# A change to a kernel

A Trainium2 kernel in Tile. Each change is traced through the code before it is run; then its result is given, and at the end why.

## The inputs

From the reference program:

~~~python
D_MODEL = 1024
BATCH = 1
SEQ = 512
DEPTH = 2
GRID_W = 64
CTX_LEN = 256
HEAD_DIM = 64
ROPE_BASE = 10000.0
EPS = 1e-6
NEG_INF = -1e30
ATTN_SCALE = HEAD_DIM ** -0.5
Q_BLOCK = 128
CHUNK = 128
A_GROUPS = 4
A_GROUP_DIM = 128
A_WIDTH = A_GROUPS * A_GROUP_DIM
B_HEADS = 4
B_QK_WIDTH = 2 * B_HEADS * HEAD_DIM
B_V_DIM = 2 * HEAD_DIM
B_V_WIDTH = B_HEADS * B_V_DIM
KV_START = 2 * A_WIDTH + B_QK_WIDTH
EVEN_IN = 2 * A_WIDTH + 2 * B_QK_WIDTH + B_V_WIDTH
EVEN_OUT = A_WIDTH + B_V_WIDTH
C_HEADS = 16
C_KV_HEADS = 4
C_GROUP = C_HEADS // C_KV_HEADS
WINDOW = 128
C_Q_WIDTH = C_HEADS * HEAD_DIM
C_KV_WIDTH = C_KV_HEADS * HEAD_DIM
C_IN = C_Q_WIDTH + 2 * C_KV_WIDTH
FFN_HIDDEN = ((8 * D_MODEL + 3 * 256 - 1) // (3 * 256)) * 256
N_EVEN = (DEPTH + 1) // 2
N_ODD = DEPTH // 2
N_MIXERS = 2
EXPAND = 2
D_INNER = EXPAND * D_MODEL
HG_HEAD_DIM = 128
HG_HEADS = D_INNER // HG_HEAD_DIM
HG_CHUNK = 32
N_HG_LAYERS = (DEPTH + 1) // 2
MLA_NOPE_DIM = 128
MLA_ROPE_DIM = 64
def setup_inputs(seed=0):
    out = dict(first_inputs(seed))
    for name, value in second_inputs(seed + 1).items():
        if name != "x":
            out[name + "_2"] = value
    return out
def setup_inputs(seed=0):
    import zlib
    import numpy as np
    out = dict(_drawn_inputs(seed))
    spreads = {}
    factors = {'norm1_g': 8.0,
     'norm2_g': 6.494,
     'sgu_b': 3.498,
     'diff_lq1': 200.0,
     'diff_lk1': 4.092,
     'diff_lq2': 4.177,
     'diff_subln_g': 8.0,
     'odd_sink': 8.0,
     'final_g': 2.7,
     'mla_qa_norm_2': 3.384,
     'ada_b_2': 3.043}
    for name, (base, spread) in spreads.items():
        noise = np.random.default_rng([zlib.crc32(name.encode()), seed]).standard_normal(out[name].shape)
        drawn = base * np.exp(spread * noise) if base else spread * noise
        out[name] = __import__('jax').numpy.asarray(drawn.astype(out[name].dtype))
    for name, factor in factors.items():
        out[name] = (out[name] * factor).astype(out[name].dtype)
    return out
~~~

## The kernel

This version passes the check below. Parts that the changes do not touch are left out, as marked.

~~~python
import math
from collections import deque
from contextlib import ExitStack
import numpy as np
import concourse.bass as bass
import concourse.tile as tile
from concourse import mybir
from concourse._compat import with_exitstack
F32 = mybir.dt.float32
F32R = mybir.dt.float32r
I32 = mybir.dt.int32
AF = mybir.ActivationFunctionType
# ... lines 13 to 15 left out
TL, TC = 512, 256
T = TL + TC
KD = D // 128
# ... lines 19 to 43 left out
class Norm:
    def __init__(self, groups):
        self.groups = groups
        self.acts = None
        self.hi = [0] * len(groups)
        self.lo = [0] * len(groups)
        self.stats = 0
class Kern:
    def __init__(self, tc, A, ctx):
        self.tc, self.A, self.nc = tc, A, tc.nc
        self.n = 0
        self.t = 0.0
        self.cp = ctx.enter_context(tc.tile_pool(name="cp", bufs=1))
        self.wp = ctx.enter_context(tc.tile_pool(name="wp", bufs=3))
        self.hp = ctx.enter_context(tc.tile_pool(name="hp", bufs=8))
        self.np = ctx.enter_context(tc.tile_pool(name="np", bufs=1))
        self.pp = ctx.enter_context(tc.tile_pool(name="pp", bufs=1, space=bass.MemoryType.PSUM))
        self.dp = ctx.enter_context(tc.tile_pool(name="dp", bufs=1, space=bass.MemoryType.DRAM))
        self.sb = None
        self.rp = tc.tile_pool(name="rp", bufs=1, side="right")
        self.rpool = self.rp.__enter__()
        self.cap = {"pj": 4, "sc": 4}
        self.live = {}
        self.banks = deque(range(8))
        self.own, self.cur = {}, None
        self.wq, self.wraw, self.wsp = deque(), deque(), deque()
        self.sides = []
        self.adone = [0, 0, 0, 0]
        self.hold = False
    def phase(self, name, **bufs):
        self.bufs = bufs
        return self.tc.tile_pool(name=name, bufs=1, reuse_waits="tile")
# ... lines 76 to 78 left out
    def tg(self, tag, shape, dt=F32, name=None):
        return self.sb.tile(shape, dt, tag=tag, bufs=self.bufs[tag], name=self.nm(name or tag))
    def t3(self, shape, dt=F32, name="t"):
        return self.tg("t3", shape, dt, name)
    def t2(self, shape, dt=F32, name="t2"):
        return self.tg("t2", shape, dt, name)
    def t6(self, shape, dt=F32, name="t6"):
        return self.tg("t6", shape, dt, name)
    def th(self, shape, dt=F32, name="h"):
        return self.hp.tile(shape, dt, tag="h", bufs=8, name=self.nm(name))
    def ac(self, shape=None, dt=F32, name="ac"):
        return self.np.tile(shape or [128, 2 * T], dt, tag="ac", bufs=8, name=self.nm(name))
    def ps(self, shape, tag="pj", key=None):
        b = self.banks.popleft()
        self.own.setdefault((key or self.cur, tag), deque()).append(b)
        return self.pp.tile(shape, F32, tag=f"b{b}", bufs=1, name=self.nm(tag))
# ... lines 95 to 100 left out
    def const(self, shape, name, dt=F32):
        return self.cp.tile(shape, dt, tag=name, name=name)
    def run(self, streams, filler=None, limit=3):
        pending, active = deque(streams), []
        fill = [filler, 0.0, None] if filler is not None else None
        while pending or active:
            self.background()
            while pending and len(active) < limit:
                active.append([pending.popleft(), self.t, None])
            for s in active:
                if s[2] is not None and s[2]():
                    s[2] = None
            pick = next((s for s in active if s[2] is None and s[1] <= self.t), None)
            if pick is None and fill is not None:
                if fill[2] is not None and fill[2]():
                    fill[2] = None
                if fill[2] is None and fill[1] <= self.t:
                    pick = fill
            if pick is None:
                cand = [s[1] for s in active + ([fill] if fill else []) + self.sides if s[2] is None]
                assert cand, "all streams wait"
                self.t = max(self.t, min(cand))
                self.background(True)
                continue
            w = self.step(pick)
            if w is StopIteration:
                if pick is fill:
                    fill = None
                else:
                    active.remove(pick)
            elif callable(w):
                pick[2] = w
            else:
                pick[1] = self.t + (w or 0.0)
        if fill is not None:
            self.run([fill[0]])
    def step(self, s):
        cur, self.cur = self.cur, id(s[0])
# ... lines 139 to 144 left out
    def side(self, gen):
        self.sides.append([gen, 0.0, None, 0.0])
# ... lines 147 to 161 left out
    def drain(self, gen):
# ... lines 163 to 167 left out
    def give(self, tag, n, key=None):
# ... lines 169 to 173 left out
    def until(cond):
        while not cond():
            yield cond
# ... lines 177 to 219 left out
    def split(self, x, shape, hi=None, lo=None, name="x"):
        if hi is None:
            hi = self.t3(shape, F32R, name + "h")
        if lo is None:
            lo = self.t3(shape, F32R, name + "l")
        self.nc.scalar.copy(hi, x)
        self.nc.vector.tensor_tensor(out=lo, in0=x, in1=hi.bitcast(F32), op=ALU.subtract)
        return hi, lo
    def want(self, *srcs):
        self.wq.extend(srcs)
    def _ahead(self, nraw, nsp):
# ... lines 231 to 236 left out
        while self.wraw and len(self.wsp) < nsp:
            src, v = self.wraw.popleft()
            a, b = src.shape[1:]
            hi = self.wp.tile([128, 1024], F32R, tag="wh", bufs=3, name=self.nm("wh"))[:, :a * b].rearrange("p (a b) -> p a b", b=b)
            lo = self.wp.tile([128, 1024], F32R, tag="wl", bufs=3, name=self.nm("wl"))[:, :a * b].rearrange("p (a b) -> p a b", b=b)
# ... lines 242 to 244 left out
    def weight(self, src):
        if not self.wsp:
            self._ahead(3, 1)
        got, hi, lo = self.wsp.popleft()
# ... lines 249 to 255 left out
    def proj(self, srcs, acts, evac, cols=BOTH):
# ... lines 257 to 260 left out
        for src in srcs:
            hi, lo = self.weight(src)
# ... lines 263 to 304 left out
    def proj_tok(self, srcs, acts, evac):
# ... lines 306 to 308 left out
        for t in range(6):
# ... lines 310 to 312 left out
            for k in range(8):
                ah, al = acts[k]
                hi, lo = ws[k // 4]
# ... lines 316 to 366 left out
    def norm(self, h, groups, l, gname, sc, sh, avail=None, gate=None, alloc=None, pre=None):
        nc = self.nc
        nm = Norm(groups)
        box = {}
        def consts():
            if "g" not in box:
                box["g"] = self.gain(gname, self.mod[l][:, 8 * sc:8 * sc + 8, :])
                box["sh"] = self.mod[l][:, 8 * sh:8 * sh + 8, :]
                if pre is not None:
                    gp = box["gp"] = self.const([128, 8, 1], self.nm("gp"))
                    nc.vector.tensor_tensor(out=gp, in0=box["g"][:, :, 0:1], in1=pre.unsqueeze(2), op=ALU.mult)
            return box["g"], box["sh"]
        def group(gi):
# ... lines 380 to 383 left out
            yield from self.until(lambda: nm.stats == gi)
            accs = [[], []] if two else [[]]
            for k in range(KD):
                if avail is not None:
                    yield from self.until(lambda: avail(gi, k))
# ... lines 389 to 399 left out
            if two:
                rs.append(self.rtile(n // 128))
# ... lines 402 to 408 left out
            if gate is not None:
                yield from self.until(gate)
            yield from self.until(lambda: self.adone[l] >= 8 * max(sc, sh) + 8)
# ... lines 412 to 416 left out
            gv = box["gp"][:, :, 0] if two else g[:, :, v]
            tp = [self.ps([128, n], "sc") for _ in range(2)]
            def low(k):
                hi, lo = (self.av(a, c0, c1) for a in nm.acts[k])
                nc.vector.scalar_tensor_tensor(out=lo, in0=tp[k % 2], scalar=shv[:, k, v:v + 1], in1=hi.bitcast(F32), op0=ALU.add, op1=ALU.subtract)
                nm.lo[gi] = k + 1
            for k in range(KD):
# ... lines 424 to 428 left out
                nm.hi[gi] = k + 1
# ... lines 430 to 444 left out
        for gi in range(len(groups)):
            self.side(group(gi))
# ... lines 447 to 454 left out
    def ada(self, first):
# ... lines 456 to 460 left out
        def load():
# ... lines 462 to 469 left out
            raws.append(raw)
# ... lines 471 to 473 left out
        for u in range(first, last):
# ... lines 475 to 478 left out
            yield from self.until(lambda: not self.hold)
# ... lines 480 to 495 left out
            nc.vector.tensor_reduce(out=o, in_=pt.rearrange("p m (j v) -> p m v j", v=32)[:, :, 0:2, :], axis=AX.X, op=ALU.add)
            bo, _ = SMALL[f"ada_b{l}"]
            b = self.small[:, bo + m:bo + m + 2].unsqueeze(2).to_broadcast([128, 2, 2])
            nc.vector.tensor_tensor(out=o, in0=o, in1=b, op=ALU.add)
# ... lines 500 to 503 left out
    def need(self, l, n):
        def wait():
            yield lambda: self.adone[l] >= n
        self.run([wait()])
    def gain(self, name, sc):
        g = self.const([128, 8, 2], self.nm("gain"))
        gb = self.sm(name).unsqueeze(2).to_broadcast([128, 8, 2])
# ... lines 511 to 525 stand in the diff
                v = 0 if c1 <= TL else 1
                self.nc.vector.scalar_tensor_tensor(out=h[k][:, c0:c1], in0=p, scalar=gate[:, k, v:v + 1], in1=h[k][:, c0:c1], op0=ALU.mult, op1=ALU.add)
        return evac
    def out_proj(self, w, acts, evac, groups, count):
        for gi, g in enumerate(groups):
            for k in range(KD):
                yield from self.proj(w(k), acts, evac(k, g), (g,))
                count[gi] = k + 1
# ... lines 534 to 542 left out
    def out_lead(self, w, acts, evac, groups, count):
# ... lines 544 to 546 left out
        for u in range(2):
            for m in range(4):
                hi, lo = self.weight(w[m][u])
                for kk in range(8):
                    k = 8 * u + kk
                    yield from self.until(lambda: acts[k] is not None)
                    ah, al = acts[k]
                    for i, (wt, a) in enumerate(((hi, ah), (hi, al), (lo, ah))):
# ... lines 555 to 560 left out
                if u:
                    evac(m, g)(ps[m])
                    count[0] = m + 1
                    self.give("pj", 1)
        for k in range(4, KD):
            yield from self.proj(w[k], acts, evac(k, g), (g,))
            count[0] = k + 1
        for gi, g in list(enumerate(groups))[1:]:
            for k in range(KD):
                yield from self.proj(w[k], acts, evac(k, g), (g,))
                count[gi] = k + 1
    BLOCKS = ((0, 5), (5, 10), (10, 16), (16, 22))
    def ffn_order(self, l):
        A = self.A
        win = [[A["ffn_in"][l, j, i] for i in range(2)] for j in range(KH)]
        wout = [[A["ffn_out"][l, m][:, j0:j1] for m in range(KD)] for j0, j1 in self.BLOCKS]
        seen = 0
        order = []
        for b, (j0, j1) in enumerate(self.BLOCKS):
# ... lines 580 to 583 left out
            order.extend(wout[b])
        return win, wout, order + wout[-1]
    def ffn(self, ws, nm, h, gate, cols, groups, count):
        nc = self.nc
        win, wout, _ = ws
# ... lines 589 to 591 left out
        def ev_g(j):
            def ev(*ps):
                s = sil[j] = self.tg("sil", [128, n])
# ... lines 595 to 597 left out
        def ev_u(j):
            def ev(*ps):
# ... lines 600 to 602 left out
                t = self.tg("hid", [128, 2, n], F32R)
                hid[j] = self.split(s, None, t[:, 0], t[:, 1])
            return ev
        seen = 0
        for b, (j0, j1) in enumerate(self.BLOCKS):
# ... lines 608 to 616 left out
            if b < len(self.BLOCKS) - 1:
                for k in range(KD):
                    yield from self.proj([wout[b][k]], acts, self.residual(h, gate, k, cols), cols)
            else:
                yield from self.out_proj(lambda k: [wout[b][k]], acts, lambda k, g: self.residual(h, gate, k, (g,)), groups, count)
    def softmax_exp(self, parts, scale):
# ... lines 623 to 632 left out
        yield sum(p.shape[1] for p, _ in parts) * 1.04 + 300
# ... lines 634 to 636 left out
        yield sum(p.shape[1] for p, _ in parts) * 0.85 + 600
        if n > 1:
            tot = self.tiny(1, "tot")
            nc.vector.tensor_tensor(out=tot, in0=sums[:, 0:1], in1=sums[:, 1:2], op=ALU.add)
# ... lines 641 to 651 left out
    def even_mixer(self, ws, nm, evac, groups, count):
        nc = self.nc
        tok, fm, wout, _ = ws
        self.sguw = self.table("sguw", [128, 4, 128])
        lam = self.const([128, 1], "lam")
        pr = self.wide(64, "pr")
        e = self.tiny(2, "le")
        for i, (q, k) in enumerate((("lq1", "lk1"), ("lq2", "lk2"))):
            nc.vector.tensor_tensor(out=pr, in0=self.sm(q), in1=self.sm(k), op=ALU.mult)
            nc.vector.tensor_reduce(out=e[:, i:i + 1], in_=pr, axis=AX.X, op=ALU.add)
# ... lines 662 to 670 left out
        def ev_u(pl, pc):
            t = self.tg("u", [128, T])
            nc.scalar.activation(t[:, :TL], pl, AF.Gelu)
            nc.scalar.activation(t[:, TL:], pc, AF.Gelu)
            u.append(t)
# ... lines 676 to 691 left out
            self.drain(self.proj([fm[m]], acts, ev_u))
        e2 = self.tiny(2, "le2")
        nc.scalar.activation(e2, e, AF.Exp)
# ... lines 695 to 711 stand in the diff
            pmL, pmC = self.ps([128, 4, 128]), self.ps([128, 2, 128])
            for n in range(6):
                pm = pmL[:, n] if n < 4 else pmC[:, n - 4]
# ... lines 715 to 717 left out
            for pm, n0, w in ((pmL, 0, 4), (pmC, 4, 2)):
                t = self.tg("rt", [128, 4, 128], name="cm")[:, :w]
                nc.vector.tensor_tensor(out=t, in0=pm, in1=bs.to_broadcast([128, w, 128]), op=ALU.add)
# ... lines 721 to 729 left out
        def ev_vv(t, pt):
            if t == 0:
                vv.append(self.t6([128, 6, 256], name="vv"))
            nc.scalar.copy(vv[-1][:, t], pt)
# ... lines 734 to 739 stand in the diff
            for gi, g in enumerate(groups):
                yield from self.until(lambda: all(a is not None for a in y[gi]))
                for k in range(KD):
                    yield from self.proj([wout[k]], y[gi], evac(k, g), ((0, g[1] - g[0]),))
                    count[gi] = k + 1
        return gen
    def pipeline(self, work, out):
        self.hold = True
        self.run([self.until(lambda: not any(self.live.values()))])
        cap = self.cap
        self.cap = {"pj": 1, "sc": 0}
        work.banks = [self.banks.popleft() for _ in range(7)]
        fill = [out(work.y), 0.0, None]
        def advance(n):
            for _ in range(n):
                self.background()
                if fill[2] is not None:
                    if not fill[2]():
                        return
                    fill[2] = None
                w = self.step(fill)
                if callable(w):
                    fill[2] = w
        work.order(advance)
        self.banks.extend(work.banks)
        self.cap = cap
        self.hold = False
        self.run([fill[0]])
# ... lines 768 to 771 left out
        out = [A["odd_out"][m] for m in range(KD)]
        return tok, fm, out, fm[8:] + tok + fm[:8] + out + out
    def odd_mixer(self, ws, nm, evac, groups, count):
        nc = self.nc
# ... lines 776 to 795 stand in the diff
        self.drain(self.first(fm[8:], nm, [ev_k, ev_k]))
        acts = nm.acts
        self.drain(self.proj_tok(tok, acts, ev_v))
# ... lines 799 to 805 stand in the diff
        tok = [[A["hg_tok"][p, i] for i in range(2)] for p in range(8)]
        out = [[A["hg_out"][m][:, 0:8], A["hg_out"][m][:, 8:16]] for m in range(KD)]
        order = []
        for h in range(16):
# ... lines 810 to 812 left out
            order.append(fm[h][3])
        return tok, fm, out, order + self.lead_order(out, 2)
    def hgrn(self, ws, nm, out):
# ... lines 816 to 828 left out
        nc.vector.tensor_scalar(out=om, in0=lb, scalar1=-1.0, scalar2=1.0, op0=ALU.mult, op1=ALU.add)
# ... lines 830 to 834 left out
        def ev_s(h, name):
            def ev(pl, pc):
                s = hd[h][name] = self.t3([128, T], name="h" + name)
                nc.scalar.activation(s[:, :TL], pl, AF.Sigmoid)
                nc.scalar.activation(s[:, TL:], pc, AF.Sigmoid)
                nc.vector.tensor_tensor(out=s[:, :TL], in0=s[:, :TL], in1=pl, op=ALU.mult)
                nc.vector.tensor_tensor(out=s[:, TL:], in0=s[:, TL:], in1=pc, op=ALU.mult)
            return ev
        def ev_f(h, d):
            def ev(pl, pc):
# ... lines 845 to 850 left out
                for sl, p in ((slice(0, TL), pl), (slice(TL, T), pc)):
                    nc.scalar.activation(f[:, sl], p, AF.Sigmoid)
                    nc.scalar.activation(kr[:, sl], p, AF.Sigmoid, scale=-1.0)
                nc.vector.tensor_scalar(out=f, in0=f, scalar1=ov, scalar2=lv, op0=ALU.mult, op1=ALU.add)
                nc.vector.tensor_scalar(out=kr, in0=kr, scalar1=ov, scalar2=None, op0=ALU.mult)
            return ev
        def ev_v(p):
            def ev(t, pt):
                if t == 0:
                    vp[p] = [self.t3([128, 3, 256], name="hv") for _ in range(2)]
# ... lines 861 to 893 left out
        def build():
            todo, there = deque(range(14)), deque()
            def load():
                if todo:
                    a = self.th([128, T], name="ha")
                    nc.sync.dma_start(out=a, in_=dram[todo.popleft()])
                    there.append(a)
            yield from self.until(lambda: stage["free"] >= BD[0])
            for _ in range(BD[0]):
                load()
            yield from self.until(lambda: "z" in stage)
            for h in range(16):
                if h >= 8:
                    yield from self.until(lambda: stage["free"] >= (14 if h < 11 else 15))
# ... lines 908 to 914 left out
                else:
                    t = [self.t3([128, T], F32R, "sp") for _ in range(2)]
                res[h] = self.split(a, None, t[0], t[1])
                load()
                yield 1100
        self.side(build())
        self.run([head(h) for h in range(16)], projections(), limit=2)
    def apv(self, v, off, dims):
        return bass.AP(tensor=v.tensor, offset=v.offset + off, ap=[list(v.ap[0])] + [list(d) for d in dims])
    def hgrn_head(self, e, vm):
# ... lines 925 to 927 left out
        ks = self.t3([128, T], name="ks")
        nc.vector.tensor_tensor(out=ks, in0=e["KR"][:, 0], in1=e["KR"][:, 1], op=ALU.add)
        for d in range(2):
            nc.vector.tensor_tensor(out=e["QP"][:, 1 - d], in0=q, in1=Pt[:, d], op=ALU.mult)
        dg = self.tg("dg", [128, 6, 32])
        sT = self.t3([128, 6, 128], name="sT")
# ... lines 934 to 949 left out
        for li, c in enumerate((1, 2, 4, 8, 16, 32, 64)):
# ... lines 951 to 958 left out
            if c <= 16:
                xc = self.t3([128, T], name="xc")
# ... lines 961 to 987 left out
            P2 = self.t3([128, 2, nb], name="P2")
# ... lines 989 to 1004 left out
        for d in range(2):
            od = orders[d]
            prev = None
            st = self.t3([128, 5, 128], name="hS")
            for i0 in (0, 3):
# ... lines 1010 to 1014 left out
                kt = self.tg("kt", [128, 3, 128])
# ... lines 1016 to 1022 left out
                for i, n in enumerate(ns):
# ... lines 1024 to 1026 left out
                    else:
                        nc.vector.scalar_tensor_tensor(out=s, in0=prev, scalar=P[:, d, n:n + 1], in1=pu[:, i], op0=ALU.mult, op1=ALU.add)
# ... lines 1029 to 1034 left out
        for n in range(6):
            out = po[n // 4][:, n % 4]
            ops = [(sT[:, n], vm[n])]
            for d in range(2):
                if (d, n) in S:
                    ops.append((e["QP"][:, 1 - d, n * 128:n * 128 + 128], S[d, n]))
# ... lines 1041 to 1043 left out
        on = self.t3([128, 6, 128], name="hon")
# ... lines 1045 to 1056 left out
        a = e["a"] = self.t3([128, T], name="hact")
# ... lines 1058 to 1081 left out
    def split2(self, a):
        return self.split(a, None, self.t2([128, TL], F32R, "sh"), self.t2([128, TL], F32R, "sl"))
    def mla(self, ws, nm, out):
        nc, A = self.nc, self.A
        wkv, wqa, wz, _, _ = ws
        kva = self.t3([128, T], name="kva")
        kp = self.t3([64, T], name="kp")
        def ev_kv(pl, pc):
            nc.scalar.copy(kva[:, :TL], pl)
            nc.vector.tensor_copy(kva[:, TL:], pc)
        def ev_kp(pl, pc):
# ... lines 1093 to 1099 stand in the diff
            nc.scalar.copy(qa[-1], pl)
        acts = None
        zt = {}
        used = [0]
        box = {}
        PTs = deque()
        def ev_z(h):
            def ev(pl):
                t = self.th([128, TL], name="z")
                zt[h] = t
                nc.vector.tensor_copy(t, pl)
# ... lines 1111 to 1114 left out
        def projections():
            yield from self.first(wkv, nm, [ev_kv, ev_kp])
            box["kv"] = True
# ... lines 1118 to 1122 left out
            box["z"] = True
            yield from out(res)
        def knorm():
            yield from self.until(lambda: "kv" in box)
            kn = self.t3([128, T], name="kn")
# ... lines 1128 to 1132 left out
            box["kn"] = self.split(kn, None, self.th([128, T], F32R, "knh"), self.th([128, T], F32R, "knl"))
            kt = box["kt"] = self.th([128, 6, 128], F32R, "kth"), self.th([128, 6, 128], F32R, "ktl")
            yield 1000
            for c0, w in ((0, 4), (4, 2)):
                yield from self.take("pj", 1)
                pT = self.ps([128, w, 128])
                for n in range(w):
                    self.tr(pT[:, n], kn[:, (c0 + n) * 128:(c0 + n + 1) * 128])
# ... lines 1141 to 1146 stand in the diff
            nc.scalar.copy(kp2[64:128], kp)
            for b in (0, 64):
                nc.vector.tensor_tensor(out=kpl[b:b + 64], in0=kp, in1=kp2[0:64].bitcast(F32), op=ALU.subtract)
            box["kp2"], box["kpl"] = kp2, kpl
        def qnorm():
            rb = yield from self.rms(qa, LAT, 256)
            qn = []
            for i in range(2):
                o, _ = SMALL["qan"]
                nc.vector.scalar_tensor_tensor(out=qa[i], in0=qa[i], scalar=self.small[:, o + i:o + i + 1], in1=rb, op0=ALU.mult, op1=ALU.mult)
                qn.append(self.split2(qa[i]))
            yield 1500
            self.give("sc", 1)
            box["qn"] = qn
        dram = [self.dp.tile([128, TL], F32, tag=f"mla{h}", name=f"mla{h}") for h in range(16)]
        pairs, heads, PT, cnt = {}, {}, {}, {}
        def pair(pr):
            yield from self.until(lambda: used[0] >= 2 * pr - 2 and (pr == 0 or pr - 1 in pairs))
            wi = self.tg("wi", [128, 1280])
            nc.sync.dma_start(out=wi, in_=A["mla_i"][pr])
            yield 3500
            M = []
            for i in range(2):
# ... lines 1170 to 1174 left out
                Mt = self.t2([128, 2, 2, 128], F32R, "M")
                yield 100
                M.append(self.split(pm, None, Mt[:, 0], Mt[:, 1]))
# ... lines 1178 to 1181 left out
            yield from self.until(lambda: "qn" in box)
            qn = box["qn"]
# ... lines 1184 to 1187 left out
                for i, (a, b) in enumerate(((wvh, qn[kt][0]), (wvh, qn[kt][1]), (wvl, qn[kt][0]))):
                    self.mm(pq, a[:, w], b, kt == 0 and i == 0, kt == 1 and i == 2)
            yield 100
            x = self.t2([128, TL], name="x")
            nc.scalar.copy(x, pq)
            yield 900
            self.give("pj", 1)
            self.rope(x, x, self.t2([128, TL], name="xs"))
            yield 4000
            q2 = [self.t2([128, TL], F32R, "q2") for _ in range(2)]
            for i in range(2):
                rows, other = slice(64 * i, 64 * i + 64), slice(64 - 64 * i, 128 - 64 * i)
                nc.scalar.copy(q2[i][rows], x[rows])
                nc.vector.tensor_tensor(out=q2[i][other], in0=x[rows], in1=q2[i][rows].bitcast(F32), op=ALU.subtract)
            pairs[pr] = (M, wvh, wvl, q2)
        def prep(h):
            pr, i = h // 2, h % 2
            yield from self.until(lambda: pr in pairs and used[0] >= h - 1)
            mh, ml = pairs[pr][0][i]
            qn = box["qn"]
# ... lines 1208 to 1218 left out
        def unit(h, qb):
            pr, i = h // 2, h % 2
            yield from self.until(lambda: h in heads and "kp2" in box)
            qah, qal = heads[h]
            knh, knl = box["kn"]
            kp2, kpl = box["kp2"], box["kpl"]
            q2 = pairs[pr][3]
# ... lines 1226 to 1235 left out
            yield from self.until(lambda: free[0] > 0)
            free[0] -= 1
            P = self.t3([128, 6, 128], name="P")
# ... lines 1239 to 1247 left out
            key = h, qb // 2
            if key not in PT:
                PT[key] = None
                yield from self.until(lambda: len(PTs) > 1)
                PT[key] = PTs.popleft(), PTs.popleft()
            yield from self.until(lambda: PT[key] is not None)
            PTh, PTl = PT[key]
            cs = slice(qb % 2 * 128, qb % 2 * 128 + 128)
            for g in range(2):
# ... lines 1257 to 1263 left out
                self.split(pT, None, PTh[:, 3 * g:3 * g + 3, cs], PTl[:, 3 * g:3 * g + 3, cs])
                yield 900
                self.give("pj", 1)
            cnt[key] = cnt.get(key, 0) + 1
        def av(h, hf):
            pr, i = h // 2, h % 2
            key = h, hf
            yield from self.until(lambda: cnt.get(key) == 2)
            kth, ktl = box["kt"]
            PTh, PTl = PT[key]
            _, wvh, wvl, _ = pairs[pr]
# ... lines 1275 to 1279 left out
            PTs.extend(PT[key])
            yield 100
            ot = self.t2([128, 2, 256], F32R, "o")
            oh, ol = self.split(po, None, ot[:, 0], ot[:, 1])
            yield 800
            self.give("pj", 1)
            yield from self.until(lambda: h in zt and (h | 1) in zt)
# ... lines 1287 to 1302 left out
        for h in range(16):
            if h % 2 == 0 and h < 14:
                streams.append(pair(h // 2 + 1))
            if h < 15:
                streams.append(prep(h + 1))
            streams += [unit(h, 0), unit(h, 1), av(h, 0), unit(h, 2), unit(h, 3), av(h, 1)]
        res = [None] * 16
        def build():
            todo, there = deque(range(14)), deque()
            def load():
                if todo:
                    a = self.t2([128, TL], name="ma")
                    nc.sync.dma_start(out=a, in_=dram[todo.popleft()])
                    there.append(a)
            yield from self.until(lambda: "z" in box)
# ... lines 1318 to 1320 left out
            for h in range(16):
                if h >= 8:
                    yield from self.until(lambda: used[0] >= 16)
                a = zt[h] if h >= 14 else there.popleft()
                if h < 8:
                    t = self.ac(dt=F32R)
                    res[h] = self.split(a, None, t[:, :TL], t[:, TL:2 * TL])
# ... lines 1328 to 1331 left out
        self.side(build())
        self.run(streams, projections(), limit=LIM)
    def post(self, y, groups, l, gname, xsrc, avail, count, store=None, xtile=None):
        nc = self.nc
        box = {}
        def group(gi):
# ... lines 1338 to 1341 left out
            xs = []
            for k in range(KD):
                yield from self.until(lambda: avail(gi, k))
                if xtile is not None and k == KD // 2:
                    xs = xtile()
                    for j in range(KD):
                        nc.sync.dma_start(out=xs[j], in_=xsrc(j, c0, c1))
# ... lines 1349 to 1381 left out
class EvenAttention:
    def __init__(self, kern, q, k, vv, u, nlam, gsub, groups):
        self.K, self.nc = kern, kern.nc
        self.q, self.k, self.vv, self.u, self.nlam, self.gsub = q, k, vv, u, nlam, gsub
        self.groups = groups
        self.units = []
        for gi, (c0, c1) in enumerate(groups):
            bs = (c0 // 128, c0 // 128 + 1)
            for p in range(4):
                self.units += [(gi, p, bs)] if c0 >= TL else [(gi, p, (b,)) for b in bs]
        self.st = [dict() for _ in self.units]
        self.y = [[None] * 8 for _ in groups]
        self.yt = {}
        self.nsplit = [0] * len(groups)
        self.room = {}
        t = kern.ac()
        self.aT = [t[:, i * T:i * T + T].rearrange("p (n c) -> p n c", c=128) for i in range(2)]
    def bank(self, b, shape, name):
        return self.K.pp.tile(shape, F32, tag=f"b{self.banks[b]}", bufs=1, name=self.K.nm(name))
    def ytile(self, gi, kk):
        if gi == len(self.groups) - 1:
# ... lines 1403 to 1405 left out
            key = gi, n // 3
# ... lines 1407 to 1411 left out
        key = gi, kk // 4
        if key not in self.room:
            self.room[key] = self.K.ac([128, 3, 2, 256], F32R, "y")
        return self.room[key][:, kk % 4]
    def scores(self, i):
        K = self.K
# ... lines 1418 to 1421 left out
        if lat:
            s["seg"] = [[], []]
            for b0, sl in ((0, slice(0, TL)), (2, slice(TL, T))):
                ps = [self.bank(b0 + m, [128, sl.stop - sl.start], "s") for m in range(2)]
                for m in range(2):
                    K.mm(ps[m], self.q[p][rows[m], bs[0] * 128:bs[0] * 128 + 128], self.k[p][rows[m], sl], True, True)
                    s["seg"][m].append((ps[m], sl))
# ... lines 1429 to 1439 left out
        nc, K, s = self.nc, self.K, self.st[i]
# ... lines 1441 to 1455 left out
    def combine(self, i):
        nc, K, s = self.nc, self.K, self.st[i]
        nb = len(self.units[i][2])
        tot = s["sums"]
        if nb == 1:
            tot = K.tiny(2, "tot").rearrange("p (m j) -> p m j", j=1)
            nc.vector.tensor_tensor(out=tot, in0=s["sums"][:, :, 0:1], in1=s["sums"][:, :, 1:2], op=ALU.add)
# ... lines 1463 to 1470 left out
        for j in range(nb):
            p0, p1 = (s["P"][:, m, j * TC:j * TC + w] for m in range(2))
            nc.vector.scalar_tensor_tensor(out=p0, in0=p1, scalar=nl[:, j:j + 1], in1=p0, op0=ALU.mult, op1=ALU.add)
# ... lines 1474 to 1477 left out
        K, s = self.K, self.st[i]
# ... lines 1479 to 1492 left out
        K, s = self.K, self.st[i]
# ... lines 1494 to 1501 left out
        nc, K, s = self.nc, self.K, self.st[i]
# ... lines 1503 to 1509 left out
    def scaled(self, i):
        nc, K, s = self.nc, self.K, self.st[i]
        s["on"] = []
        for j, po in enumerate(s["po"]):
            on = K.tg("on", [128, 128])
# ... lines 1515 to 1518 left out
            s["on"].append(on)
    def back(self, i):
        K, s = self.K, self.st[i]
# ... lines 1522 to 1525 left out
    def result(self, i):
# ... lines 1527 to 1532 left out
        hi, lo = (y[:, a, c:c + 128 * len(bs)] for a in range(2))
        f = s["f"].rearrange("p n c -> p (n c)")
        nc.scalar.activation(hi, f, AF.Identity, scale=self.gsub)
        nc.vector.scalar_tensor_tensor(out=lo, in0=f, scalar=self.gsub, in1=hi.bitcast(F32), op0=ALU.mult, op1=ALU.subtract)
# ... lines 1537 to 1539 left out
    def split_u(self, gi):
        kk = self.nsplit[gi]
        if kk < 4:
            c0, c1 = self.groups[gi]
            y = self.ytile(gi, kk)
            self.y[gi][kk] = self.K.split(self.u[kk][:, c0:c1], None, y[:, 0], y[:, 1])
            self.nsplit[gi] += 1
    def order(self, fill):
        n = len(self.units)
        for i in range(n + 3):
            for step, d in ORDER:
# ... lines 1551 to 1555 left out
                        self.split_u(gi)
                elif 0 <= i - d < n:
                    if step[-1] in "01":
                        getattr(self, step[:-1])(i - d, int(step[-1]))
# ... lines 1560 to 1567 stand in the diff
            for pr in range(2):
                for j in range(4):
                    self.units += [(gi, pr, b, j) for b in ((0, 1), (2, 3))[gi]]
        self.st = [dict() for _ in self.units]
        self.y = [[None] * KD for _ in groups]
        self.yt = [[None] * KD for _ in groups]
        self.buf = [kern.ac()[:, :1280].rearrange("p (i n c) -> p i n c", i=2, c=128) for _ in range(4)]
    def bank(self, b, shape, name):
        return self.K.pp.tile(shape, F32, tag=f"b{self.banks[b]}", bufs=1, name=self.K.nm(name))
    def scores(self, i):
        K, s = self.K, self.st[i]
        gi, pr, b, j = self.units[i]
        t0 = s["t0"] = max(b - 1, 0)
# ... lines 1581 to 1586 stand in the diff
        parts = [("A", 0, 3, t0 * 128), ("B", 0, 2, TL)] if mid else [("A", 0, 2, TL), ("A", 2, 2, t0 * 128)]
        for w, o, n, k0 in parts:
            for m, (a, x) in enumerate(((0, 0), (0, 1), (1, 0))):
                for h in range(2):
                    rows = slice(64 * h, 64 * h + 64)
                    K.mm(s[w][h][:, o:o + n], self.q[c][a][rows, b * 128:b * 128 + 128], self.k[pr][x][rows, k0:k0 + 128 * n], m == 0 and o == 0, m == 2)
# ... lines 1593 to 1595 left out
    def maxima(self, i, h):
        nc, K, s = self.nc, self.K, self.st[i]
        _, pr, b, j = self.units[i]
        c = 4 * pr + j
        so, _ = SMALL["sink"]
        sink = K.small[:, so + 2 * c + h:so + 2 * c + h + 1]
        wm = K.wmask
        a = s["A"][h]
        for e, m in ((0, 0), (2, 1)) if s["mid"] else ((3, 1),) if b == 0 else ((2, 0),):
            nc.vector.tensor_tensor(out=a[:, e], in0=a[:, e], in1=wm[:, m], op=ALU.add)
# ... lines 1606 to 1616 left out
    def exps(self, i, h):
        nc, K, s = self.nc, self.K, self.st[i]
        _, pr, _, j = self.units[i]
        c = 4 * pr + j
# ... lines 1621 to 1627 left out
    def total(self, i):
        nc, K, s = self.nc, self.K, self.st[i]
        tot, sums = K.tiny(2, "tot"), s["sums"]
        if s["mid"]:
            nc.vector.tensor_reduce(out=tot, in_=sums, axis=AX.X, op=ALU.add)
        else:
            nc.vector.tensor_tensor(out=tot, in0=sums[:, :, 0], in1=sums[:, :, 2], op=ALU.add)
# ... lines 1635 to 1654 left out
    def values(self, i):
        K, s = self.K, self.st[i]
        _, pr, b, _ = self.units[i]
        x = K.ps([128, 2, 128], key=self)
# ... lines 1659 to 1661 left out
        for n, t in enumerate(s["keys"]):
            for h in range(2):
                K.mm(s["po"][64 * h:64 * h + 64], self.v[t // 3][:, t % 3, (2 * pr + h) * 64:(2 * pr + h) * 64 + 64], s["PT"][:, h, n], False, n == len(s["keys"]) - 1)
    def result(self, i):
        nc, K, s = self.nc, self.K, self.st[i]
        gi, pr, b, j = self.units[i]
        c = 4 * pr + j
# ... lines 1669 to 1672 left out
        if self.yt[gi][c] is None:
            n = 3 if c < 6 else 2
            t = K.ac([128, 3, 2, 256], F32R, "y") if n == 3 else K.tg("yy", [128, 2, 2, 256], F32R, "y")
# ... lines 1676 to 1679 left out
        K.split(o, None, y[:, 0, sl], y[:, 1, sl])
# ... lines 1681 to 1684 left out
        K = self.K
# ... lines 1686 to 1704 left out
             ("maxima1", 0), ("copies2", 1), ("exps1", 0), ("values", 1), ("result", 1), ("fill", 1))
ORDER = (("scores", 0), ("combine", 1), ("result", 3), ("stats", 2), ("transposes", 1), ("maxima0", 0), ("copies", 1), ("exps0", 0), ("scaled", 2),
         ("maxima1", 0), ("exps1", 0), ("fill", 2), ("back", 2), ("values", 1), ("split_u", 0), ("fill", 3))
EW = (0, 0, 0)
# ... lines 1709 to 1714 stand in the diff
AL = 4
PHASES = ("L0a", "L0b", "L1a", "L1b", "F", "H", "M")
@with_exitstack
def net(ctx, tc, A, phases=PHASES):
    nc = tc.nc
    K = Kern(tc, A, ctx)
    K.load_consts()
    h = [K.th([128, T], name="h") for _ in range(KD)]
    K.pace = 20000
    K.cv = [K.silu_c("cv1"), K.silu_c("cv2")]
    K.mod = [K.const([128, n, 2], f"mod{l}") for l, n in enumerate((48, 48, 24, 24))]
    K.xd = K.dp.tile([KD, 128, TL], F32, tag="xd", name="xd")
    K.xd2 = K.dp.tile([KD, 128, TL], F32, tag="xd2", name="xd2")
    K.side(K.ada(K.ADA[{"L0a": 0, "L0b": 0, "L1a": 1, "L1b": 1, "F": 2, "M": 3}[phases[0]]]))
# ... lines 1729 to 1739 left out
    def done(count):
        return lambda gi, k: count[gi] > k
    def resid(l, i):
        return lambda k, g: K.residual(h, K.mod[l][:, 8 * i:8 * i + 8, :], k, (g,))
    def copy_to(y):
        def evac(k, g):
# ... lines 1746 to 1750 left out
        return evac
# ... lines 1752 to 1756 left out
    if "L0a" in phases:
        count = [0, 0, 0]
        nxt = None
        K.pace = 9000
        with K.phase("e", t6=6, u=4, rt=5, sguw=1, on=2) as K.sb:
            nxt = K.norm(h, G3, 0, "n2g0", 4, 3, done(count), gate=lambda: count[1] == KD) if "L0b" in phases else None
            K.even_mixer(w["L0a"], nm, resid(0, 2), G3, count)
        K.pace = 20000
# ... lines 1765 to 1767 left out
    if "L0b" in phases:
        count1 = [0, 0]
        with K.phase("f0", hid=7, sil=3) as K.sb:
            nxt = K.norm(h, BOTH, 1, "n1g1", 1, 0, done(count1)) if "L1a" in phases else None
            K.need(0, 48)
            K.drain(K.ffn(w["L0b"], nm, h, K.mod[0][:, 40:48, :], BOTH, BOTH, count1))
        nm = nxt
    if start("L1a"):
# ... lines 1776 to 1782 stand in the diff
    if start("L1b"):
        nm = K.norm(h, HALVES, 1, "n2g1", 4, 3)
    count3 = [KD, 0, 0]
# ... lines 1786 to 1789 left out
    if "L1b" in phases:
        with K.phase("f1", hid=7, sil=3) as K.sb:
# ... lines 1792 to 1798 left out
    if "H" in phases:
        with K.phase("hg", t6=6, t3=8, dg=2, kt=1, hgm=1) as K.sb:
# ... lines 1801 to 1809 left out
            if nxt is None:
                K.run([K.until(lambda: count5[1] == KD)])
# ... lines 1812 to 1816 left out
    if "M" in phases:
        K.need(3, 24)
        K.rp.__exit__(None, None, None)
        with K.phase("m", t3=4, t6=2, t2=22, wi=1) as K.sb:
            y2 = [None] * KD
            count6, count7 = [0, 0], [0, 0]
            K.post(y2, HALVES, 3, "post1", lambda k, c0, c1: K.xd2[k][:, c0:c1], done(count6), count7,
                   lambda k, c0, c1: nc.sync.dma_start(out=A["out"][k][:, c0:c1], in_=y2[k][:, c0:c1]),
                   lambda: [t[:, i * 256:i * 256 + 256] for t in [K.t2([128, TL], name="xr") for _ in range(KD // 2)] for i in range(2)])
            K.mla(w["M"], nm, lambda acts: K.out_lead(w["M"][3], acts, copy_to(y2), HALVES, count6))
            K.run([K.until(lambda: count7[1] == KD)])
# ... lines 1828 to 1832 left out
class _Tail:
    def __init__(self, count):
        self.count = count
    def __setitem__(self, i, v):
        self.count[i + 1] = v
def _prep(x):
# ... lines 1839 to 1853 left out
    qh = [kv * 4 + g for pr in range(2) for g in range(4) for kv in (2 * pr, 2 * pr + 1)]
# ... lines 1855 to 1877 left out
    A["wmask"] = C(np.stack([np.where(ki >= qi, 0.0, NEG), np.where(ki <= qi, 0.0, NEG)], 1).astype(np.float32))
# ... lines 1879 to 1914 left out
_INS = ["hT", "c2T", "small", "ident", "cos", "sin", "wmask", "hgm", "sguw", "ada", "even_fm", "even_tok", "even_out", "ffn_in", "ffn_out",
# ... lines 1916 to 1927 left out
    for i, (shape, dtype) in enumerate(_OUTS):
# ... lines 1929 to 1934 left out
~~~

## The check

Each version is built for the chip and then run in the instruction-level simulator with its race detector on. The run must end, and the outputs must be finite and agree with the reference within bounds. A version can fail by a data race, a semaphore race, a deadlock, NaN or inf, wrong values, a read of memory that it has not written, or a refusal by the build. The simulator fills memory that was never written with NaN and refuses most reads of bytes that still belong to an earlier tile. Tile gives a tile its slot at its first write; tiles of one tag take their slots in the order in which the code first writes them, while other ready work may be reordered; a deadlock over slots is found when the kernel is built.

## Change 1, to the kernel above

~~~diff
--- before.py
+++ after.py
@@ -511,15 +511,22 @@
         self.nc.vector.tensor_scalar(out=g, in0=sc, scalar1=1.0, scalar2=None, op0=ALU.add)
         self.nc.vector.tensor_tensor(out=g, in0=g, in1=gb, op=ALU.mult)
         return g
+    def swap(self, x, xs):
+        for b in range(x.shape[0] // 32):
+            s = b ^ 1
+            self.nc.sync.dma_start(out=xs[32 * b:32 * b + 32], in_=x[32 * s:32 * s + 32])
     def rope(self, out, x, xs):
         nc = self.nc
         p = x.shape[0]
-        for b in range(p // 32):
-            s = b ^ 1
-            nc.sync.dma_start(out=xs[32 * b:32 * b + 32], in_=x[32 * s:32 * s + 32])
         nc.vector.tensor_tensor(out=xs[:p], in0=xs[:p], in1=self.sin[:p], op=ALU.mult)
         nc.vector.tensor_tensor(out=x, in0=x, in1=self.cos[:p], op=ALU.mult)
         nc.vector.tensor_tensor(out=out, in0=x, in1=xs[:p], op=ALU.add)
+    def later(self, x, xs, f):
+        self.swap(x, xs)
+        def gen():
+            yield RL, RL
+            f()
+        self.side(gen())
     def residual(self, h, gate, k, cols):
         def evac(*ps):
             for p, (c0, c1) in zip(ps, cols):
@@ -695,17 +702,20 @@
         nc.vector.scalar_tensor_tensor(out=lam, in0=e2[:, 0:1], scalar=LAM_INIT, in1=e2[:, 1:2], op0=ALU.add, op1=ALU.subtract)
         nc.vector.tensor_scalar(out=nlam, in0=lam, scalar1=-1.0, scalar2=None, op0=ALU.mult)
         q, k = [], []
-        cur = []
+        cur, turned = [], []
         def ev_qk(dst):
             def ev(pl, pc):
                 if len(dst) % 2 == 0:
                     cur[:] = [self.t6([128, 2, T], name="qk")]
                 d = cur[0][:, len(dst) % 2]
                 dst.append(d)
-                x = self.tg("rt", [128, TL])
+                x, xs = self.tg("rt", [128, TL]), self.tg("rt", [128, TL])
                 nc.scalar.copy(x, pl)
                 nc.scalar.copy(d[:, TL:], pc)
-                self.rope(d[:, :TL], x, self.tg("rt", [128, TL]))
+                def turn():
+                    self.rope(d[:, :TL], x, xs)
+                    turned.append(d)
+                self.later(x, xs, turn)
             return ev
         def chunk_mlp(g):
             yield from self.take("pj", 2)
@@ -734,6 +744,7 @@
         for gi in range(2):
             self.drain(self.proj_tok(tok[2 + gi], acts, ev_vv))
         self.need(0, 24)
+        self.run([self.until(lambda: len(turned) == 8)])
         self.pipeline(EvenAttention(self, q, k, vv, u, nlam, gsub, groups), self.group_out(wout, evac, groups, count))
     def group_out(self, wout, evac, groups, count):
         def gen(y):
@@ -776,20 +787,24 @@
         tok, fm, wout, _ = ws
         self.wmask = self.table("wmask", [128, 2, 128])
         k, q = [], []
-        def turned(pl):
+        ready = set()
+        def turned(pl, key, hi, lo):
             t = self.tg("yy", [128, 2, TL])
             nc.scalar.copy(t[:, 0], pl)
-            self.rope(t[:, 0], t[:, 0], t[:, 1])
-            return t[:, 0]
+            def turn():
+                self.rope(t[:, 0], t[:, 0], t[:, 1])
+                self.split(t[:, 0], None, hi, lo)
+                ready.add(key)
+            self.later(t[:, 0], t[:, 1], turn)
         def ev_k(pl, pc):
             hi, lo = self.t3([128, T], F32R, "kh"), self.t3([128, T], F32R, "kl")
             k.append((hi, lo))
             self.split(pc, None, hi[:, TL:], lo[:, TL:])
-            self.split(turned(pl), None, hi[:, :TL], lo[:, :TL])
+            turned(pl, ("k", len(k) - 1), hi[:, :TL], lo[:, :TL])
         def ev_q(pl):
             t = self.tg("q", [128, 2, TL], F32R)
             q.append((t[:, 0], t[:, 1]))
-            self.split(turned(pl), None, *q[-1])
+            turned(pl, ("q", len(q) - 1), *q[-1])
         v = [self.t3([128, 3, 256], name="v") for _ in range(2)]
         def ev_v(t, pt):
             nc.scalar.copy(v[t // 3][:, t % 3], pt)
@@ -799,7 +814,7 @@
         for m in range(8):
             self.drain(self.proj([fm[m]], acts, ev_q, (LAT,)))
         self.need(1, 24)
-        self.pipeline(OddAttention(self, q, k, v, groups), self.group_out(wout, evac, groups, count))
+        self.pipeline(OddAttention(self, q, k, v, groups, ready), self.group_out(wout, evac, groups, count))
     def hg_order(self):
         A = self.A
         fm = [[A["hg_fm"][h, i] for i in range(4)] for h in range(16)]
@@ -1093,7 +1108,11 @@
             x = self.t2([64, TL], name="x")
             nc.scalar.copy(x, pl[0:64])
             nc.vector.tensor_copy(kp[:, TL:], pc[0:64])
-            self.rope(kp[:, :TL], x, self.t2([64, TL], name="xs"))
+            xs = self.t2([64, TL], name="xs")
+            def turn():
+                self.rope(kp[:, :TL], x, xs)
+                box["kp"] = True
+            self.later(x, xs, turn)
         qa = []
         def ev_qa(pl):
             qa.append(self.t2([128, TL], name="qa"))
@@ -1141,6 +1160,7 @@
                 self.split(pT, None, kt[0][:, c0:c0 + w], kt[1][:, c0:c0 + w])
                 yield 1000
                 self.give("pj", 1)
+            yield from self.until(lambda: "kp" in box)
             kp2 = self.th([128, T], F32R, "kp2")
             kpl = self.th([128, T], F32R, "kpl")
             nc.scalar.copy(kp2[0:64], kp)
@@ -1560,8 +1580,8 @@
                     else:
                         getattr(self, step)(i - d)
 class OddAttention:
-    def __init__(self, kern, q, k, v, groups):
-        self.K, self.nc = kern, kern.nc
+    def __init__(self, kern, q, k, v, groups, ready):
+        self.K, self.nc, self.ready = kern, kern.nc, ready
         self.q, self.k, self.v = q, k, v
         self.units = []
         for gi in range(len(groups)):
@@ -1581,6 +1601,7 @@
         mid = s["mid"] = 0 < b < 3
         s["keys"] = [t0, t0 + 1, t0 + 2, 4, 5] if mid else [4, 5, t0, t0 + 1]
         c = 4 * pr + j
+        K.run([K.until(lambda: self.ready >= {("q", c), ("k", pr)})])
         n = 3 if mid else 4
         s["A"] = [self.bank(2 * (i % 2) + h, [128, n, 128], "s") for h in range(2)]
         s["B"] = [self.bank(4 + h, [128, 2, 128], "s") for h in range(2)] if mid else None
@@ -1709,6 +1730,7 @@
 LIM = 8
 NP = (800, 0)
 AH = 2
+RL = 3500
 PP = (800, 200)
 BD = (6, 4)
 AK = 7
@@ -1776,7 +1798,7 @@
         nm = K.norm(h, BOTH, 1, "n1g1", 1, 0)
     if "L1a" in phases:
         count2 = [0, 0]
-        with K.phase("o", t3=6, q=8, yy=2, wmask=1) as K.sb:
+        with K.phase("o", t3=6, q=8, yy=3, wmask=1) as K.sb:
             nxt = K.norm(h, HALVES, 1, "n2g1", 4, 3, done(count2), gate=lambda: count2[1] > 0) if "L1b" in phases else None
             K.odd_mixer(w["L1a"], nm, resid(1, 2), HALVES, count2)
         nm = nxt
~~~

### Trace

**Step 1. Hunks in order.**
- Helpers: `rope` loses its partition-swap DMAs. A new `swap(x, xs)` issues them. `later` issues `swap` at once and emits `f` from a side after `yield RL, RL`.
- Even `ev_qk`: two `rt` tiles, with the rope in `turn`; the list `turned` is filled.
- `even_mixer` end: a run until `len(turned) == 8`.
- Odd: `turned(pl, key, hi, lo)` defers rope and split; `ready` is a set of keys passed to `OddAttention`.
- MLA `ev_kp`: x and xs in `t2`, with the rope deferred and `box["kp"]` set.
- `knorm`: waits for `"kp"` before kp2.
- `OddAttention.__init__` and `scores`: the set is stored, and each unit waits on it.
- Constant `RL = 3500`; `yy` goes from 2 to 3.

**Step 2. Even rope.** For the first q tile, `nc.scalar.copy(x, pl)` fills [128,512] and `nc.scalar.copy(d[:, TL:], pc)` fills columns 512..767. `swap` then runs b=0..3 with s=1,0,3,2, so xs rows 0-31 come from x rows 32-63, and so on. All 128 rows of xs are written. `turn` later multiplies xs by sin and x by cos, and adds them into `d[:, :TL]`. Could the in-place write of x overtake the DMAs that read it? Both are accesses to a tracked tile, the DMAs are recorded first, and Tile generates the wait. The same holds for xs.

Does the count reach 8? B_QK_WIDTH is 512, so there are 4 tiles of 128 for q and 4 for k, and each appends once. `self.run([self.until(lambda: len(turned) == 8)])` stands before `self.pipeline(...)`, so no score reads an unturned tile.

**Step 3. Slots of `rt`.** Five slots, two per call. The sixth first write waits for tiles 1 or 2, whose last accessors are the Vector instructions of the first `turn`. Those need only the scalar copy, the four DMAs, the `sin` and `cos` tables and `d`, which already has its slot. Nothing in that chain needs tile 6, so no cycle is visible. A projection over 768 columns with 24 matmuls per output tile also lasts longer than 3.5 µs at N/2.4 ns each, so a turn is normally emitted before the next call.

**Step 4. The tuple yield and the sides.** `yield RL, RL` gives (3500, 3500). The handling of sides stands in left-out lines 139 to 161. A side entry has four fields, `[gen, 0.0, None, 0.0]`, and constants such as `PP = (800, 200)` exist, but the printed lines do not settle how a tuple is consumed. That stays open.

**Step 5. Odd readiness.** `ev_k` appends before it computes `("k", len(k) - 1)`, giving keys 0 and 1. `ev_q` gives 0..7. In `scores`, the first unit has pr=0, j=0, c=0 and needs {("q",0),("k",0)}; a middle unit has pr=1, j=0, c=4 and needs ("q",4),("k",1); the last has c=7. The operand indices `self.q[c]` and `self.k[pr]` are the same numbers. The context columns of k are split immediately. `turn` adds the key only after `self.split(t[:, 0], None, hi, lo)`, so the reads find written data.

Can the nested `K.run` assert "all streams wait"? `cand` includes `self.sides` whose `s[2]` is None, and a timed rope side is one of them. The turn takes no PSUM bank, so the zero "sc" cap does not matter.

**Step 6. Space of the odd phase.** `yy` tiles are 2·512·4 = 4096 bytes. The phase holds 6·3072 + 8·4096 + 3·4096 + 1024 = 64512 bytes. The growth is one tile of 4 KiB. The other pools' totals cannot be formed from the printed lines. Phase "hg" with t3=8 alone takes 24576, and its six t6 tiles take 36864 if they are [128, 2, T]; with dg 2·768 and kt 1536 that makes 64512 before hgm. The right-side pool is still open there too. No overflow is indicated.

**Step 7. MLA k part.** `ev_kp` writes kp[:, TL:] at once. x and xs are [64,512], and `swap` runs b=0,1 and fills all 64 rows. `turn` writes kp[:, :TL] and then sets `box["kp"]`. `knorm` reads kp only after `yield from self.until(lambda: "kp" in box)`. `box = {}` stands below `ev_kp`, but the closure is called only after it is bound. Before this wait `self.give("pj", 1)` has returned the bank, so the wait holds no PSUM.

**Step 8. Every remaining caller of `rope`.** Its body no longer writes xs before `nc.vector.tensor_tensor(out=xs[:p], in0=xs[:p], in1=self.sin[:p], op=ALU.mult)`. Who fills xs for each caller?
- Even `turn`: `later` does.
- Odd `turn`: `later` does.
- `ev_kp`'s `turn`: `later` does.
- `pair(pr)` in `mla`: the printed lines, touched by no hunk, are `nc.scalar.copy(x, pq)`, `yield 900`, `self.give("pj", 1)`, `self.rope(x, x, self.t2([128, TL], name="xs"))`.

In `pair`, the xs tile is created inside the argument list, so no other line can hold its name and no `swap` reaches it. For pr=0, p is 128 and the first access to xs is the sin multiply, which reads all 128×512 elements. The same instruction is also the tile's first write, so a slot is given, but its input bytes were never written under this tile. The tile comes from `t2`, 22 slots of 2048 bytes in phase "m". The slot holds either the NaN fill, bytes left from the phase before, or an earlier t2 tile's data. The fault repeats for all 8 pairs.

**Step 9. Does something later hide it?** The result goes through `op=ALU.add` into x, then into q2, which `unit` takes for the rotary scores. If the read were tolerated, NaN or wrong scores would follow, but the read itself comes first. The default `PHASES` includes "M", so `pair` runs.

**Step 10. Weighing.** The even, odd and k-part deferrals close on their printed waits. The uncertain items are the tuple handling and the unseen space total. The certain fault is the unfed xs in `pair`, present on every schedule. It should be met as a read of a tile's memory that nobody wrote. NaN or wrong values would be its later form, and a refusal at build is less likely because the instruction is legal and writes the tile.

Verdict before the run: it reads memory that it has not written, or goes out of bounds (chance of passing: 2 in 100).

### Result

The version read memory that it had not written, or went out of bounds.

~~~text
RuntimeError: Attempt to read data for sbuf tensor xs_4409_29116 (id: 3046) accessed memory that's potentially conflicting with
  - sp_4167_27527 (line 80, id: 2843)
~~~

## Trying a fix

Step 8 found it. The tensor `xs_4409_29116` is the unfed `xs` of `pair`, read by the sin multiply in `rope`; `sp_4167_27527` (line 80, the line of `tg`) is the earlier tile whose bytes it still holds. A repair has to call `swap` on a named `xs` before `rope`.

~~~diff
--- before.py
+++ after.py
@@ -1213,5 +1213,8 @@
             yield 900
             self.give("pj", 1)
-            self.rope(x, x, self.t2([128, TL], name="xs"))
+            xs = self.t2([128, TL], name="xs")
+            self.swap(x, xs)
+            yield RL
+            self.rope(x, x, xs)
             yield 4000
             q2 = [self.t2([128, TL], F32R, "q2") for _ in range(2)]
~~~

`swap` writes all 128 rows of `xs` in four DMAs before the sin multiply, so the tile's first access is a write again. The tile count in `t2` is unchanged and the bank is already given back, so the added `yield RL` holds no PSUM. Other streams may now create `t2` tiles between the swap and the rope, which shifts the slot order. The unseen handling of the pair yield and the space total stay as risks. Chance of passing: 83 in 100.

The patched version passed the check.

The run confirms that swapping into a named `xs` before `rope` closes the fault and that no second one stood behind it; the patched version was not run on a chip. The patch cures the fault and keeps every part of the change. `yield RL` only paces `pair`: Tile orders the swap and the multiply by the tile's accesses. No run tested that line alone.

## Why change 1 failed

The deciding rule, that most reads of bytes which still belong to an earlier tile are refused, is stated with the check, and the message shows it for this read. A slot given at the first write brings no data for an instruction that also reads the tile. In the kernel before the change, the DMA loop inside `rope` protected this call.

By the code a chip would be harmed too: the rotated query would be built from stale bytes in place of swapped x (not run).

The trace in hindsight. The verdict before the run was right. Step 8 decided it, by going through every caller of `rope` and asking who fills xs. The sums of step 6 come out at 64512 bytes both times. Step 3 infers from the duration of the matmuls that a turn is normally emitted before the next call, and the printed code does not support that: `run` picks what to emit by `self.t`, and `mm`, `drain`, the yields of `proj` and the handling of sides stand in left-out lines. The verdict does not rest on it. Step 8 left three possible contents of the slot; the message shows the second, bytes from the phase before. Steps 4 and 6 rested on left-out lines: how a side takes `yield RL, RL`, and the full space total. The patched version keeps both and passes, so the simulator and build accept them; its pass also covers the deferred turns of steps 2, 3, 5 and 7. The trace named no second fault, and none showed.

To carry over. When a helper loses the lines that fill a scratch operand, list every call of the helper, untouched ones included, and find the write of that scratch before each. A tile created inside the argument list of a helper that neither keeps nor returns it can be filled by nobody else.
